# A change to a kernel

A Trainium2 kernel in raw Bass. Each change is traced through the code before it is run; then its result is given, and at the end why.

## The inputs

From the reference program:

~~~python
D_MODEL = 1024
BATCH = 1
SEQ = 512
DEPTH = 1
CHUNK = 64
LEFT_CHUNKS = 8
BAND = (LEFT_CHUNKS + 1) * CHUNK
N_HEADS = 8
HEAD_DIM = 64
D_ATTN = N_HEADS * HEAD_DIM
D_CONV = 512
CONV_K = 31
MAX_REL = 128
D_FF = 2816
FFN_CONV_K = 3
EPS = 1e-6
NEG_INF = -1e30
IN_WIDTHS = (D_ATTN, D_ATTN, D_ATTN, D_CONV, D_CONV, D_MODEL, D_MODEL)
D_IN = D_ATTN * 3 + D_CONV * 2 + D_MODEL * 2
N_MEM = 256
R_HEAD = 64
R_HEADS = D_MODEL // R_HEAD
R_WIDTH = R_HEADS * R_HEAD
R_LORA_W = 64
R_LORA_A = 64
R_LORA_G = 160
LNX_EPS = 64e-5
N_HEADS_2 = 16
N_KV = 4
N_HG = N_HEADS_2 // N_KV
CMP_BLOCK = 32
CMP_STRIDE = 16
CMP_HIDDEN = 256
SEL_BLOCK = 64
SEL_TOPK = 16
WINDOW = 512
Q_BLOCK = 32
FORCE_SCORE = 1e4
REL_BUCKETS = 32
REL_MAX_DIST = 128
CA_HEADS = 4
CA_HEAD_DIM = D_MODEL // CA_HEADS
CONV_W = 3
NORM_EPS = 1e-6
QK_EPS = 1e-6
RWKV_COLS = 3 * R_WIDTH + R_LORA_W + R_LORA_A + R_LORA_G
NSA_KV = N_KV * HEAD_DIM
NSA_COLS = N_HEADS_2 * HEAD_DIM + 6 * NSA_KV + 3 * N_HEADS_2
def setup_inputs(seed=0):
    out = dict(first_inputs(seed))
    for name, value in second_inputs(seed + 1).items():
        if name != "x":
            out[name + "_2"] = value
    return out
def setup_inputs(seed=0):
    import zlib
    import numpy as np
    out = dict(_drawn_inputs(seed))
    spreads = {}
    factors = {'b_ada': 2.892,
     'b_in': 7.749,
     'b_dw_conv': 7.42,
     'b_conv_ln': 8.0,
     'b_conv_o': 8.0,
     'b_dw_ffn': 8.0,
     'rel_bias_2': 64.0,
     'norm_mix_2': 4.876,
     'rwkv_w2_2': 23.049,
     'rwkv_a0_2': 4.537,
     'rwkv_kk_2': 64.0,
     'rwkv_ka_2': 8.0,
     'rwkv_lnx_w_2': 64.0,
     'rwkv_lnx_b_2': 64.0,
     'nsa_q_gain_2': 64.0,
     'nsa_k_gain_2': 64.0,
     'cmp_pe_k_2': 64.0,
     'cmp_pe_v_2': 29.672,
     'norm_cross_2': 33.752,
     'norm_mem_2': 39.551,
     'ca_q_gain_2': 38.569,
     'ca_k_gain_2': 43.718,
     'norm_ffn_2': 33.664,
     'ffn_conv_b_2': 47.088,
     'cmp_w1_k_2': 3.88,
     'cmp_w2_k_2': 3.86,
     'cmp_w1_v_2': 3.45,
     'cmp_w2_v_2': 2.901}
    for name, (base, spread) in spreads.items():
        noise = np.random.default_rng([zlib.crc32(name.encode()), seed]).standard_normal(out[name].shape)
        drawn = base * np.exp(spread * noise) if base else spread * noise
        out[name] = __import__('jax').numpy.asarray(drawn.astype(out[name].dtype))
    for name, factor in factors.items():
        out[name] = (out[name] * factor).astype(out[name].dtype)
    return out
~~~

## The kernel

This version passes the check below. Parts that the changes do not touch are left out, as marked.

~~~python
from collections import namedtuple
from contextlib import ExitStack
import numpy as np
import concourse.bass as bass
from concourse import mybir
ALU = mybir.AluOpType
ACT = mybir.ActivationFunctionType
F32 = mybir.dt.float32
F32R = mybir.dt.float32r
AX_X = mybir.AxisListType.X
P = 128
S = 512
D = 1024
DT = D // P
DH = 64
# ... lines 16 to 19 left out
CHUNK = 64
# ... lines 21 to 26 left out
HG = H2 // N_KV
# ... lines 28 to 34 left out
W_SLOTS = 4
# ... lines 36 to 42 left out
ADA_FIRST, ADA_LATE = 16, 32
# ... lines 44 to 48 left out
assert N_RING % W_SLOTS == 0 and N_RING + ADA_LATE == N_UNITS
# ... lines 50 to 52 left out
for _name, _n in STREAM:
    if _name in SPLIT:
        assert U0[_name] % S_SLOTS == 0
# ... lines 56 to 71 left out
CONSTS = [("ident", 128), ("ones", 128), ("blk", 128), ("strict_up", 64), ("incl_up", 64), ("up16", 64),
          ("lo16", 64), ("lo_off", 64), ("eye64", 64), ("scan", 512)]
K0 = {}
N_CONST = 0
for _name, _n in CONSTS:
    K0[_name] = N_CONST
# ... lines 78 to 115 left out
def build_program(nc, stream, cols, const, onehot, c_rows, x_t, mem_t, line1, table2, w2a2, g2, cmp_w2, out, scratch, rows):
    with ExitStack() as ctx:
        def sb(name, shape):
            return ctx.enter_context(nc.sbuf_tensor(name, shape, F32))
        def sem(name):
            return ctx.enter_context(nc.semaphore(name))
        X = sb("X", [P, DT, S])
        h_at = nc.sbuf_base
        H = sb("H", [P, DT, S])
# ... lines 125 to 127 left out
        CON = sb("CON", [P, N_CONST])
        SQ = sb("SQ", [P, 4, S])
        ST = sb("ST", [P, 2, S])
        MOD = sb("MOD", [P, 48])
        GM = sb("GM", [P, 5 * DT])
        OMU = sb("OMU", [P, 28])
        DEC = sb("DEC", [P, DT, S // CHUNK])
        GT = sb("GT", [P, S // P, 3 * H2])
        CW2 = sb("CW2", [P, 2, P + DH])
        TAB = sb("TAB", [BUCKETS, H2])
        SM = sb("SM", [P, 64])
        SEL = sb("SEL", [P, P])
# ... lines 140 to 146 stand in the diff
            width = dict(CONSTS)[name]
            return CON[lo:hi, K0[name]:K0[name] + (n or width)]
        s_prm = sem("params_loaded")
        s_x = sem("x_loaded")
        w_full = [sem(f"w_full{j}") for j in range(W_SLOTS)]
        unit_done = sem("unit_done")
        s_ev = sem("banks_read")
        s_act = sem("act_step")
        s_dve = sem("dve_step")
        s_pe = sem("pe_step")
        s_bar = sem("stage_end")
# ... lines 158 to 211 left out
        e_kk = sem("kk_ready")
        e_sq = sem("kk_squared")
        e_ss = sem("kk_summed")
        e_root = sem("kk_norm_ready")
        e_rp = sem("bonus_terms_ready")
        e_bs = sem("bonus_summed")
        e_done = sem("tile_prepared")
        c_pe = sem("chunk_products")
        c_act = sem("chunk_copies")
        c_dve = sem("chunk_vector_steps")
        q_pe = sem("state_products")
        q_act = sem("state_copies")
        q_dve = sem("state_vector_steps")
        s_sel = sem("selector_steps")
        n_rstd = sem("rstd_spread")
        n_h = sem("nsa_input_ready")
        n_hi = sem("nsa_input_high_ready")
        n_lo = sem("nsa_input_low_ready")
        r_mean = sem("rout_mean_ready")
        r_cent = sem("rout_centred")
        r_sqr = sem("rout_squared")
        r_var = sem("rout_squares_summed")
        r_root = sem("rout_deviation_ready")
        r_rec = sem("rout_reciprocal_ready")
        r_bon = sem("rout_bonus_biased")
        r_wide = sem("rout_reciprocal_spread")
# ... lines 238 to 246 left out
        class Steps:
            def __init__(self, s):
                self.s, self.n = s, 0
            def inc(self, ins):
                ins.then_inc(self.s, 1)
                self.n += 1
            def link(self, eng, ins):
                self.inc(ins)
# ... lines 255 to 258 left out
        def pe_unit(pe, stage, n, j, i, per, rhs, bank, ev_wait, lo=0):
# ... lines 260 to 264 left out
            for k, r in enumerate(rhs):
                last = nc.tensor.matmul(bank, W[:, slot, (lo + k) * P:(lo + k + 1) * P], r,
# ... lines 267 to 275 left out
        def act_project(act, stage, dst, n_units, bias=None, func=ACT.Identity, width=S):
            base = BASE[stage]
            u0 = U0[stage]
            with act.Fori(0, n_units // 4) as i:
                for j in range(4):
                    act.wait_ge(unit_done, 4 * i + (u0 + j + 1))
                    b = 0.0 if bias is None else PRM[:, bass.ds(C0[bias[0]] + bias[1] + j + 4 * i, 1)]
                    nc.scalar.activation(dst[:, 4 * i + j, 0:width], psum[j][:, 0:width], func, bias=b)\
                        .then_inc(s_ev, 1)
        def split_weights(pool, stage):
            n = dict(STREAM)[stage]
            u0, p0 = U0[stage], 2 * SPLIT0[stage]
            def one(j, i=None, per=1):
                u = u0 + j
                slot, half = u % W_SLOTS, u % S_SLOTS
                at = 0 if i is None else per * i
                pool.wait_ge(w_full[slot], 16 * (u // W_SLOTS + 1) + (0 if i is None else 16 * (per // W_SLOTS) * i))
                pool.wait_ge(unit_done, at + (u - S_SLOTS + 1))
                nc.gpsimd.tensor_tensor(WH[:, half, :], W[:, slot, :], ZERO[:, 0:1].to_broadcast([P, D]), ALU.add)\
                    .then_inc(s_split, 1)
                pool.wait_ge(s_split, 2 * at + (p0 + 2 * j + 1))
# ... lines 297 to 303 left out
        def pe_split(out_ap, stage, u, w, hi, lo, start, stop):
            w = slice(w * P, (w + 1) * P)
            w_hi, w_lo = WH[:, u % S_SLOTS, w], WL[stage][u % S_SLOTS][:, w]
            nc.tensor.matmul(out_ap, w_hi, hi, start=start, stop=False)
            nc.tensor.matmul(out_ap, w_hi, lo, start=False, stop=False)
            return nc.tensor.matmul(out_ap, w_lo, hi, start=False, stop=stop)
        def pe_unit_split(pe, stage, j, i, per, hi, lo, bank, ev_wait, first=0, ready=None):
# ... lines 311 to 314 left out
            for k in range(len(hi)):
                if ready is not None:
                    ready(k)
                last = pe_split(bank, stage, u, first + k, hi[k], lo[k], start=(k == 0), stop=(k == len(hi) - 1))
            return last
        def pe_project_split(pe, stage, hi, lo, n_units):
            e0 = BASE[stage].ev
            with pe.Fori(0, n_units // 4) as i:
                for j in range(4):
                    pe_unit_split(pe, stage, j, i, 4, hi, lo, psum[j][:, :], 4 * i + (e0 + j - 3)).then_inc(unit_done, 1)
# ... lines 325 to 330 left out
        def dve_norm_lo(dve, stage, hi, lo, shift=None):
            base = BASE[stage]
            for k in range(DT):
                dve.wait_ge(s_act, base.act + DT + 1 + k + 1)
                if shift is None:
                    ins = nc.vector.tensor_tensor(lo[k], H[:, k, :], hi[k], ALU.subtract)
                else:
                    ins = nc.vector.scalar_tensor_tensor(lo[k], H[:, k, :], shift[:, k:k + 1], hi[k], ALU.add,
                                                         ALU.subtract)
                ins.then_inc(s_dve, 1)
        def act_hi(act, hi, src):
            for k, dst in enumerate(hi):
                nc.scalar.activation(dst, src[k], ACT.Copy).then_inc(s_act, 1)
        def dve_lo(dve, first, hi, src, lo):
            for k, dst in enumerate(lo):
                dve.wait_ge(s_act, first + k + 1)
                nc.vector.tensor_tensor(dst, src[k], hi[k], ALU.subtract).then_inc(s_dve, 1)
        def pe_norm(pe, stage, n, width=S):
            base = BASE[stage]
            for k in range(n):
                pe.wait_ge(s_act, base.act + k + 1)
                nc.tensor.matmul(psum[7][:, 0:width], con("ones"), SQ[:, k % 4, 0:width],
# ... lines 353 to 369 left out
        def dve_norm(dve, stage, src, dst, gain, n, shift=None, width=S):
            base = BASE[stage]
            dve_rstd(dve, stage, n, width)
            for k in range(n):
                nc.vector.scalar_tensor_tensor(dst[:, k, 0:width], src[:, k, 0:width], gain[:, k:k + 1],
                                               ST[:, 0, 0:width], ALU.mult, ALU.mult).then_inc(s_dve, 1)
            if shift is not None:
                for k in range(n):
                    dve.wait_ge(s_dve, base.dve + 2 + k + 1)
                    nc.vector.tensor_scalar_add(dst[:, k, 0:width], dst[:, k, 0:width], shift[:, k:k + 1])
# ... lines 380 to 388 left out
        def pe_turn(pe, stage, blocks, split=False):
            base = BASE[stage]
            for b, four in enumerate(blocks):
# ... lines 392 to 395 left out
                for q, src in enumerate(four):
                    last = nc.tensor.transpose(psum[b % 4][:, q * P:(q + 1) * P], src, con("ident"))
                last.then_inc(s_pe, 1)
        def act_turn(act, stage, dsts):
            base = BASE[stage]
            for b, dst in enumerate(dsts):
                act.wait_ge(s_pe, base.pe + b + 1)
                n = dst.shape[-1] if len(dst.shape) == 2 else dst.shape[-1] * dst.shape[-2]
                src = psum[b % 4][:, 0:n]
                if len(dst.shape) == 3:
                    src = src.rearrange("p (a b) -> p a b", b=dst.shape[-1])
                nc.scalar.activation(dst, src, ACT.Copy).then_inc(s_act, 1)
        def dve_turn_lo(dve, stage, hi, lo):
            base = BASE[stage]
            for b, dst in enumerate(lo):
                dve.wait_ge(s_act, base.act + b + 1)
                nc.vector.tensor_tensor(dst, psum[b % 4][:, :], hi[b], ALU.subtract).then_inc(s_dve, 1)
        SCORE_BANK = (0, 1, 6)
        def pe_attend(pe, stage, units):
            a0 = BASE[stage].att
            n = len(units)
            for i in range(n + 3):
                if i < n:
# ... lines 419 to 421 left out
                    for c, (q, k) in enumerate(zip(u["q"], u["k"])):
# ... lines 423 to 425 left out
                if 2 <= i < n + 2:
# ... lines 427 to 431 left out
                    for b in range((u["nk"] + P - 1) // P):
                        w = min(P, u["nk"] - b * P)
                        out_t, in_t = psum[2 + j % 2][0:w, b * P:(b + 1) * P], PB3[:, j % 3, b * P:b * P + w]
                        if w == P:
                            last = nc.tensor.transpose(out_t, in_t, con("ident"))
                        else:
                            last = nc.tensor.matmul(out_t, in_t, con("ident"), start=True, stop=True)
                    last.then_inc(s_tr, 1)
                if i >= 3:
# ... lines 441 to 445 left out
                    for b, v in enumerate(u["v"]):
# ... lines 447 to 450 left out
        def dve_attend(dve, stage, units, steps):
            a0 = BASE[stage].att
            n = len(units)
            for i in range(n + 3):
                if i < n:
# ... lines 456 to 462 left out
                    if u["bias"] is None:
                        ins = nc.vector.tensor_scalar(buf, src, u["scale"], None, ALU.mult)
                    else:
                        ins = nc.vector.scalar_tensor_tensor(buf, src, u["scale"], u["bias"], ALU.mult, ALU.add)
                    ins.then_inc(s_sfree, 1)
# ... lines 468 to 473 left out
                if i >= 3:
# ... lines 475 to 490 left out
                    if u["add"]:
                        dve.wait_ge(s_of, a0 + j)
                        ins = nc.vector.scalar_tensor_tensor(u["out"], src, f, u["out"], ALU.mult, ALU.add)
                    else:
                        ins = nc.vector.tensor_scalar(u["out"], src, f, None, ALU.mult)
                    ins.then_inc(s_of, 1)
        def act_attend(act, stage, units):
            a0 = BASE[stage].att
            n = len(units)
            for i in range(n + 2):
# ... lines 501 to 509 left out
                if i >= 2:
# ... lines 511 to 517 left out
                    nc.scalar.activation(PT3[0:w, j % 2, 0:nb * P], psum[2 + j % 2][0:w, 0:nb * P], ACT.Copy)\
                        .then_inc(s_pt, 1)
        TURN, SUM = 3, 4
        def pe_pairs(pe, stage, units, blocks=None):
            a0, n = BASE[stage].pair, len(units)
            for i in range(n + SUM):
# ... lines 524 to 540 left out
                if i >= SUM:
                    j = i - SUM
                    u = units[j]
                    bank = psum[6 + u["pair"] % 2]
                    if u["first"]:
                        if u["pair"] >= 2:
                            for done in p_out:
                                pe.wait_ge(done, BASE_OUT[stage] + u["pair"] - 1)
# ... lines 549 to 561 left out
        def act_pairs(act, stage, units, out):
            a0, n = BASE[stage].pair, len(units)
            for i in range(n + SUM + 2):
                if TURN <= i < n + TURN:
# ... lines 566 to 570 left out
                    nc.scalar.activation(PT[stage][j % 2][0][:, 0:w], psum[4][:, 0:w], ACT.Copy).then_inc(p_pt[0], 1)
# ... lines 572 to 611 left out
        def pool_pairs(pool, stage, units):
            a0 = BASE[stage].pair
            for i, u in enumerate(units):
                pool.wait_ge(p_rec, a0 + i + 1)
                for c in range(2):
                    m = 16 + 2 * (i % 4) + c
                    p = PB[stage][i % 4][c][:, 0:u["nk"]]
                    if u["gate"] is None:
                        ins = nc.gpsimd.tensor_scalar(p, p, SM[:, m:m + 1], None, ALU.mult)
                    else:
                        ins = nc.gpsimd.tensor_scalar(p, p, SM[:, m:m + 1], u["gate"][c], ALU.mult, ALU.mult)
                    ins.then_inc(p_nrm, 1)
        def act_out1(act, pair):
            nc.scalar.activation(OT1P[0][pair], psum[6 + pair % 2][:, :], ACT.Copy).then_inc(p_out[0], 1)
# ... lines 626 to 629 left out
        def half_out2(pair, c):
            h = 2 * HG * (pair // HG) + HG * c + pair % HG
            lo = DH * (h % 2)
            return OT2[h // 2][lo:lo + DH, :], psum[6 + pair % 2][DH * c:DH * (c + 1), :]
        def act_out2(act, pair):
            nc.scalar.activation(*half_out2(pair, 0), ACT.Copy).then_inc(p_out[0], 1)
        def dve_out2(dve, pair):
            nc.vector.tensor_copy(*half_out2(pair, 1)).then_inc(p_out[1], 1)
        def pe_blocks(pe):
            for qi in range(S // P):
                for c in range(2):
                    for p in range(2):
                        for hg in range(HG):
                            lo = DH * c
                            at = (qi * 8 + HG * p + hg) % 16 * 32
# ... lines 645 to 653 left out
                        last = nc.tensor.transpose(psum[4 + 2 * c + p][:, qi * P:(qi + 1) * P], src, con("ident"))
# ... lines 655 to 737 left out
        def late_modulation(dve, n):
            for j in range(4):
                dve.wait_ge(late_full[j], 16 * (n + 1))
                at = ADA_FIRST + 4 * n + j
                nc.vector.scalar_tensor_tensor(AW[:, j, :], AW[:, j, :], 1.0, CB, ALU.mult, ALU.mult,
                                               accum_out=MOD[:, at:at + 1]).then_inc(s_late, 1)
        def act_mix(act, stage, per, bias_a, bias_b, y, hi):
# ... lines 745 to 749 left out
            def first_part(n):
                act.wait_ge(s_ev, e0 + n + 1)
                nc.scalar.activation(hi[n], y[n], ACT.Copy).then_inc(s_act, 1)
# ... lines 753 to 764 left out
        def dve_mix(dve, stage, per, y, bias, hi, lo):
# ... lines 766 to 771 left out
            def second_part(n):
                dve.wait_ge(s_act, a0 + n + 1)
                nc.vector.tensor_tensor(lo[n], y[n], hi[n], ALU.subtract).then_inc(s_dve, 1)
# ... lines 775 to 803 left out
        def act_up(act, stage, both):
            base = BASE[stage]
            e0, u0, c0, t0, g0 = base.ev, U0[stage], base.conv, base.tap, base.gelu
            w, b = ("w_dw_ffn", "b_dw_ffn") if both else ("ffn_conv", "ffn_conv_b")
            with act.Fori(0, FT // 2) as i:
                for j in range(2):
                    act.wait_ge(s_ev, 4 * i + (e0 + 2 * j - 2))
                    for h in range(2 if both else 1):
# ... lines 812 to 817 left out
                    t = SQ[:, 2 * j + (1 if both else 0), :]
                    nc.scalar.activation(t, t, ACT.Gelu_apprx_tanh if both else ACT.Silu).then_inc(s_gelu, 1)
                    act.wait_ge(s_prod, 2 * i + (base.prod + j + 1))
                    nc.scalar.activation(HIDS[0][:, 2 * i + j, :], SQ[:, 2 * j, :], ACT.Copy).then_inc(s_hi, 1)
        def dve_up(dve, stage, both):
            base = BASE[stage]
            e0, u0, c0, t0, g0, d0 = base.ev, U0[stage], base.conv, base.tap, base.gelu, base.dve
            w = "w_dw_ffn" if both else "ffn_conv"
            nh = 2 if both else 1
            with dve.Fori(0, FT // 2) as i:
                for j in range(2):
                    for h in range(nh):
                        off = FT * h
                        t, bank = SQ[:, 2 * j + h, :], psum[2 * j + h]
                        dve.wait_ge(s_tap, 2 * nh * i + (t0 + nh * j + h + 1))
                        nc.vector.scalar_tensor_tensor(t[:, 1:S], bank[:, 0:S - 1], taps(w, off + j, i, 1),
                                                       t[:, 1:S], ALU.mult, ALU.add).then_inc(s_dve, 1)
                    for h in range(nh):
                        off = FT * h
                        t, bank = SQ[:, 2 * j + h, :], psum[2 * j + h]
                        dve.wait_ge(s_dve, 2 * nh * i + (d0 + nh * j + h + 1))
                        ins = nc.vector.scalar_tensor_tensor(t[:, 2:S], bank[:, 0:S - 2], taps(w, off + j, i, 0),
                                                             t[:, 2:S], ALU.mult, ALU.add)
                    ins.then_inc(s_conv, 1)
                    dve.wait_ge(s_gelu, 2 * i + (g0 + j + 1))
                    if both:
# ... lines 844 to 868 left out
        def act_down(act, stage, dst):
            base = BASE[stage]
            act.wait_ge(unit_done, U0[stage] + FT)
            for n in range(0, DT, 2):
                nc.scalar.activation(dst[:, n, :], psum[n][:, :], ACT.Copy)
        def dve_down(dve, stage, dst):
            base = BASE[stage]
            dve.wait_ge(unit_done, U0[stage] + FT)
            for n in range(1, DT, 2):
                nc.vector.tensor_copy(dst[:, n, :], psum[n][:, :])
# ... lines 879 to 904 left out
        def dve_heads(dve, stage, src, n, group, gain, width, dim):
            base = BASE[stage]
            for t in range(0, n, 4):
# ... lines 908 to 915 left out
                for k in range(4):
                    ins = nc.vector.scalar_tensor_tensor(src[t + k], src[t + k], gain[t + k], SQ[:, k // group, 0:width],
                                                         ALU.mult, ALU.mult)
                    ins.then_inc(s_dve, 1 if k < 3 else 1 + 4 - 4 // group)
# ... lines 920 to 932 left out
        for name, at, stages in (("WL_A", 60, ("mix1", "mixo1", "up1", "down1", "cao", "up2", "down2")),
                                 ("WL_N", 36, ("nsa",)), ("WL_Q", 16, ("caq",))):
            whole = weights(at, name)
            WL.update(dict.fromkeys(stages, [whole[:, half, :] for half in range(S_SLOTS)]))
        halves = [rounded(at, 2, f"WL_C{at}").rearrange("p a b -> p (a b)") for at in (34, 26)]
        WL.update({"mix2": halves, "mixo2": halves})
# ... lines 939 to 941 left out
        def rlist(at, name):
            return [rtiles(a, 1, f"{name}{k}")[0] for k, a in enumerate(at)]
# ... lines 944 to 965 left out
        RT, AT, BT, KT = BIG[:, 0:8, :], BIG[:, 8:16, :], BIG[:, 16:24, :], BIG[:, 24:32, :]
# ... lines 967 to 972 left out
        YR = RT
# ... lines 974 to 1012 left out
        for pair in range(H2 // 2):
            p, hg = pair // HG, pair % HG
            for qi in range(S // P):
                nk = P * (qi + 1)
                for br, (keys, vcol) in enumerate(((KS, 0), (KW, N_KV * DH))):
# ... lines 1018 to 1026 left out
        def blocks2(pair, c):
            p, at = pair // HG, 32 * (pair % HG)
            g = 2 * p + c
            return VCT[at:at + N_CMP, g * DH:(g + 1) * DH], PCT[2 * p + c][at:at + N_CMP, :]
# ... lines 1031 to 1034 left out
                units3.append(dict(
                    q=[Q3[:, 2 * h + c, qi * P:(qi + 1) * P] for c in range(2)],
                    k=[K3[:, 2 * h + c, :] for c in range(2)], nk=N_MEM, bias=None, scale=(D // CA_HEADS) ** -0.5,
                    v=[VT3[:, b, h * 256:(h + 1) * 256] for b in range(2)],
                    out=O3[:, qi, h * 256:(h + 1) * 256], gate=None, add=False, guard=False))
        free = TMP + tiles(51, 2) + h_tiles + [SQ[:, k, :] for k in range(4)] + [ST[:, k, :] for k in range(2)]
        HANDED = [free[9 * p:9 * p + 9] for p in range(2)]
        ND, MD, MO, N2, M2, Rs, U0s, Us, TS = free[18:27]
        N4, M4, M8, F2, U1s, TN = ND, MD, N2, M2, Rs, U0s
        N_CH = S // CHUNK
        def pair3(ap):
# ... lines 1046 to 1064 stand in the diff
                XI, FT2 = HANDED[c % 2][6:8]
# ... lines 1066 to 1073 stand in the diff
                    pe.wait_ge(c_act, 11 * c + cop[n])
                operands = {
                    1: (b, a), 2: (a, b), 3: (k, a), 4: (b, r), 5: (k, r), 6: (b, eye()), 7: (k, eye()), 8: (v, eye()),
                    9: (loc(MD), loc(ND)),
                    10: (loc(ND), loc(MD)),
                    11: (loc(M2), loc(XI)),
                    12: (loc(M2), loc(N2)),
                    13: (loc(N2), loc(M2)),
                    14: (loc(M4), loc(XI)),
                    15: (loc(N4), loc(M4)),
                    16: (loc(M8), loc(XI)),
                    17: (loc(MO), loc(XI)),
# ... lines 1086 to 1137 stand in the diff
                            .then_inc(q_act, 1)
        def dve_rchunks(dve):
# ... lines 1140 to 1179 stand in the diff
        UK = U0["rkv"]
        EH = float(np.exp(-0.5))
        def pe_rprep(pe):
            pe.wait_ge(s_lora, 16)
            def sums(j):
                pe.wait_ge(e_sq, j + 1)
                nc.tensor.matmul(psum[5][:, :], con("blk"), SQ[:, 0, :], start=True, stop=True).then_inc(e_ss, 1)
                pe.wait_ge(e_rp, j + 1)
                nc.tensor.matmul(psum[6][:, :], con("blk"), SQ[:, 1, :], start=True, stop=True).then_inc(e_bs, 1)
            for j in range(DT):
                if j:
# ... lines 1191 to 1201 left out
        def act_rprep(act):
            sw, a, cs, ex, rt = TMP[0], TMP[1], TMP[2], TMP[3], TMP[4]
            for j in range(DT):
# ... lines 1205 to 1209 left out
                for q, dst in enumerate((KT, RT, RV)):
                    act.wait_ge(unit_done, UK + 3 * j + q + 1)
                    nc.scalar.activation(dst[:, j, :], psum[q][:, :], ACT.Copy, scale=OMU[:, 4 + 3 * j + q:5 + 3 * j + q])\
# ... lines 1213 to 1222 left out
        def dve_rprep(dve, steps):
# ... lines 1224 to 1226 left out
            for j in range(DT):
                k, r, v = KT[:, j, :], RT[:, j, :], RV[:, j, :]
                for q, dst in enumerate((k, r, v)):
                    dve.wait_ge(e_keep, 3 * j + q + 1)
                    V.scalar_tensor_tensor(dst[:, 1:S], psum[q][:, 0:S - 1], prm("mu", 4 + 3 * j + q), dst[:, 1:S],
# ... lines 1232 to 1235 left out
                steps.link(dve, V.tensor_tensor_scan(cs, con("scan"), sw, 0.0, ALU.mult, ALU.add))
# ... lines 1237 to 1244 left out
                V.tensor_copy(DEC[:, j, :], inc[:, CHUNK - 1:S:CHUNK])
# ... lines 1246 to 1253 left out
                V.scalar_tensor_tensor(AT[:, j, :], kk, -1.0, ex, ALU.mult, ALU.mult)
# ... lines 1255 to 1260 left out
        SQUARED_AT = {u: n for n, u in enumerate((0, 1, 2, 3, 6, 7, 8, 9, 12, 13, 16, 17))}
        SUMMED_AT, ROOTED_AT, INVERTED_AT = (4, 10, 18), (5, 11, 19), (6, 12)
        SPREAD_AT = {u: n for n, u in enumerate((8, 9, 10, 11, 13, 14, 15, 16))}
        VAR_AT = {u: j for j, u in enumerate((2, 3, 4, 5, 7, 8, 9, 10))}
        OUT_AT = 12
        def spread(bank, q, src):
            return nc.tensor.matmul(bank, SEL[32 * q:32 * q + 32, :], src[32 * q:32 * q + 32, :], start=True, stop=True)
        def pe_nsa(pe):
            base = BASE["nsa"]
            blk = con("blk")
            nc.tensor.matmul(psum[7][:, :], con("ones", lo=DH, hi=DH + 1), RROW, start=True, stop=True).then_inc(n_rstd, 1)
# ... lines 1272 to 1281 left out
            def head_spread(n, bank):
# ... lines 1283 to 1285 left out
                spread(psum[bank][:, :], n % 4, ST[:, n // 4 % 2, :]).then_inc(m_wide, 1)
            for u in range(20):
                pe_unit_split(pe, "nsa", u, 0, 0, *HNP, psum[u % 4][:, :], base.ev + u - 3,
                              ready=(lambda k: pe.wait_ge(n_lo, k + 1)) if u == 0 else None).then_inc(unit_done, 1)
                if u < 8:
                    if u:
                        pe.wait_ge(r_cent, u)
                    nc.tensor.matmul(psum[4][:, :], blk, RT[:, u, :], start=True, stop=True).then_inc(r_mean, 1)
# ... lines 1294 to 1318 left out
        def act_nsa(act):
            base = BASE["nsa"]
            for k in range(DT):
                act.wait_ge(n_h, k + 1)
                nc.scalar.activation(HNP[0][k], H[:, k, :], ACT.Copy).then_inc(n_hi, 1)
# ... lines 1324 to 1329 left out
            for u in range(20):
                act.wait_ge(unit_done, U0["nsa"] + u + 1)
                nc.scalar.activation(NSA[:, u, :], psum[u % 4][:, :], ACT.Copy).then_inc(s_ev, 1)
# ... lines 1333 to 1340 left out
                if 1 <= u <= 8:
# ... lines 1342 to 1344 left out
                    nc.scalar.activation(RSQ[(u - 1) % 2], RT[:, u - 1, :], ACT.Square).then_inc(r_sqr, 1)
# ... lines 1346 to 1351 left out
        def dve_nsa(dve):
# ... lines 1353 to 1367 left out
            def head_norm(n, bank):
# ... lines 1369 to 1371 left out
                V.scalar_tensor_tensor(tile, tile, gain, psum[bank][:, :], ALU.mult, ALU.mult).then_inc(m_app, 1)
            for u in range(20):
                if u < 8:
                    dve.wait_ge(r_mean, u + 1)
                    V.scalar_tensor_tensor(RT[:, u, :], psum[4][:, :], -1.0 / DH, RT[:, u, :], ALU.mult, ALU.add)\
# ... lines 1377 to 1385 left out
                if u >= OUT_AT:
                    j = u - OUT_AT
                    dve.wait_ge(r_wide, 2 * j + 2)
                    V.scalar_tensor_tensor(RT[:, j, :], RT[:, j, :], prm("lnx_w", j), psum[4][:, :], ALU.mult, ALU.mult)\
# ... lines 1390 to 1392 left out
                    V.tensor_tensor(RT[:, j, :], RT[:, j, :], BON[:, j, :], ALU.add).then_inc(r_add, 1)
                    dve.wait_ge(r_add, j + 1)
                    V.tensor_tensor(RT[:, j, :], psum[6][:, :], RT[:, j, :], ALU.mult).then_inc(r_out, 1)
# ... lines 1396 to 1398 left out
        block = ctx.enter_context(nc.Block())
        @block.sync
        def _(sp):
            sp.dma_start(PRM[:], cols[:, :]).then_inc(s_prm, 16)
            sp.dma_start(CON[:], const[:, :]).then_inc(s_prm, 16)
            for j in range(W_SLOTS):
                sp.dma_start(W[:, j, :], stream[j]).then_inc(w_full[j], 16)
            for lo, hi, skip in ((1, ADA_FIRST // W_SLOTS, 0), (ADA_FIRST // W_SLOTS, N_RING // W_SLOTS, ADA_LATE)):
                with sp.Fori(lo, hi) as i:
# ... lines 1408 to 1414 left out
        def _(pool):
# ... lines 1416 to 1427 left out
            pool.tensor_copy(line[:, 0:383], line[:, 383:384].to_broadcast([H1, 383])).then_inc(s_pool, 1)
# ... lines 1429 to 1436 left out
            pool.memset(BIAS1[0:CHUNK, :, S - CHUNK:S], NEG).then_inc(s_pool, 1)
# ... lines 1438 to 1470 left out
        def _(pe):
# ... lines 1472 to 1476 left out
            nc.tensor.matmul(psum[2][:, 0:P], BIG[:, 64, 0:P], con("blk"), start=True, stop=True).then_inc(s_sel, 1)
# ... lines 1478 to 1533 left out
            for kind in range(2):
                blk = (BLK, BLK_V)[kind]
                pe.wait_ge(s_blk, 1 + 2 * kind)
                for q in range(4):
                    slot = (U0["cmp"] + 4 * kind + q) % W_SLOTS
                    pe.wait_ge(w_full[slot], 16 * ((U0["cmp"] + 4 * kind + q) // W_SLOTS + 1))
# ... lines 1540 to 1598 left out
        def _(act):
# ... lines 1600 to 1636 left out
            for k in range(4):
                act.wait_ge(s_act, base.act + 5 + k + 1)
                nc.scalar.activation(CVP[0][k], CV[:, k, :], ACT.Copy).then_inc(s_act, 1)
# ... lines 1640 to 1661 left out
            for j in range(3):
                act.wait_ge(unit_done, U0["rlora"] + j + 1)
                nc.scalar.activation(ZL[:, j, :], psum[j][:, :], ACT.Copy, scale=OMU[:, j:j + 1]).then_inc(s_act, 1)
# ... lines 1665 to 1678 left out
            for g in range(N_KV):
                lo = DH * (g % 2)
# ... lines 1681 to 1683 left out
            for kind, dst in enumerate((HC, HV)):
                act.wait_ge(unit_done, U0["cmp"] + 4 * (kind + 1))
# ... lines 1686 to 1733 left out
        def _(dve):
# ... lines 1735 to 1746 left out
            def modulate(j, i=None):
# ... lines 1748 to 1752 left out
                at = MOD[:, j:j + 1] if i is None else MOD[:, bass.ds(W_SLOTS * i + j, 1)]
# ... lines 1754 to 1844 left out
            for g in range(N_KV):
                lo = DH * (g % 2)
# ... lines 1847 to 1857 left out
            for half in range(2):
                for g in range(N_KV):
                    lo = DH * (g % 2)
# ... lines 1861 to 1939 left out
def kernel(**inputs):
# ... lines 1941 to 1948 left out
    both = np.concatenate([panels(one["w_attn_o"]), panels(one["w_conv_o"])], 2)
# ... lines 1950 to 2006 left out
~~~

## The check

Each version is built for the chip and then run in the instruction-level simulator with its race detector on. The run must end, and the outputs must be finite and agree with the reference within bounds. A version can fail by a data race, a semaphore race, a deadlock, NaN or inf, wrong values, a read of memory that it has not written, or a refusal by the build. The simulator fills memory that was never written with NaN and refuses most reads of bytes that still belong to an earlier tile.

## Change 1, to the kernel above

~~~diff
--- before.py
+++ after.py
@@ -140,7 +140,8 @@
         big_at = nc.sbuf_base
         BIG = sb("BIG", [P, 68, S])
         HR = nc.alloc_sbuf_tensor_at("HR", [P, DT, S], F32R, offset=h_at)
-        psum = [ctx.enter_context(nc.psum_tensor(f"bank{b}", [P, S], F32)) for b in range(8)]
+        BANKS = ctx.enter_context(nc.psum_tensor("banks", [P, 8, S], F32))
+        psum = [BANKS[:, b, :] for b in range(8)]
         def prm(name, j=0, n=1):
             return PRM[:, C0[name] + j:C0[name] + j + n]
         def con(name, n=None, lo=0, hi=P):
@@ -1046,19 +1047,70 @@
             return ap.rearrange("p (j c) -> p j c", c=CHUNK)
         def mask3(name):
             return con(name).rearrange("p (j c) -> p j c", j=1).to_broadcast([P, DT, CHUNK])
+        HALF = DT // 2 * CHUNK
+        def halves(b):
+            return BANKS[:, b:b + 2, 0:HALF]
+        def halves4(b):
+            return halves(b).rearrange("p h (j c) -> p h j c", c=CHUNK)
+        def two_halves(ap):
+            return ap.rearrange("p (h n) -> p h n", h=2)
+        def two_halves4(ap):
+            return ap.rearrange("p (h j c) -> p h j c", h=2, c=CHUNK)
+        def mask4(name):
+            return con(name).rearrange("p (h j c) -> p h j c", h=1, j=1).to_broadcast([P, 2, DT // 2, CHUNK])
+        APART = [1, 6, 2, 7, 3, 8, 4, 5, 9, 10, 11, 12, 13, 14, 15, 16, 17, 18, 19]
+        AT_STEP = {n: k + 1 for k, n in enumerate(APART)}
+        BANK = {n: 2 * (k % 3) for k, n in enumerate(APART[:8])}
+        BANK.update({9: 4, 10: 5, 11: 0, 12: 1, 13: 2, 14: 3, 15: 4, 16: 5, 17: 0, 18: 1, 19: 2})
         def pe_rchunks(pe):
             def full(tile, c):
-                return lambda lo, j: tile[lo:lo + DH, j, c * CHUNK:(c + 1) * CHUNK]
+                return 0, lambda lo, j: tile[lo:lo + DH, j, c * CHUNK:(c + 1) * CHUNK]
             def loc(tile):
-                return lambda lo, j: tile[lo:lo + CHUNK, j * CHUNK:(j + 1) * CHUNK]
+                return 1, lambda lo, j: tile[lo:lo + CHUNK, j * CHUNK:(j + 1) * CHUNK]
             def eye():
-                return lambda lo, j: CON[lo:lo + DH, K0["ident"] + lo:K0["ident"] + lo + DH]
-            def products(done, bank, *pairs):
+                return 0, lambda lo, j: CON[lo:lo + DH, K0["ident"] + lo:K0["ident"] + lo + DH]
+            def half_of(time, lo, j):
+                return CHUNK - lo if time and j >= DT // 2 else lo
+            def product(out_ap, over_time, j, lo, lhs, rhs, start, stop):
+                (time, lhs), (time_r, rhs) = lhs, rhs
+                assert time == time_r
+                at, to = half_of(time, lo, j), half_of(over_time, lo, j)
+                return nc.tensor.matmul(out_ap[to:to + CHUNK, :], lhs(at, j), rhs(at, j), start=start, stop=stop)
+            def products(done, where, over_time, *pairs):
+                for k in range(DT // 2):
+                    for q, (lhs, rhs) in enumerate(pairs):
+                        for j in (k, k + DT // 2):
+                            for lo in (0, CHUNK):
+                                last = product(where(j), over_time, j, lo, lhs, rhs, start=(q == 0),
+                                               stop=(q == len(pairs) - 1))
+                last.then_inc(done, 1)
+            def mixed(done, over_time, turning, staying):
+                where = two_banks(6)
+                both = turning + staying if over_time else staying + turning
+                for k in range(DT // 2):
+                    j = k + DT // 2
+                    apart_from = psum[6][:, j * CHUNK:(j + 1) * CHUNK]
+                    for q, (lhs, rhs) in enumerate(both):
+                        for lo in (0, CHUNK):
+                            product(where(k), over_time, k, lo, lhs, rhs, start=(q == 0), stop=(q == len(both) - 1))
+                        if q < len(turning):
+                            for lo in (0, CHUNK):
+                                product(where(j), over_time, j, lo, *turning[q], start=(q == 0),
+                                        stop=(q == len(turning) - 1))
+                    for q, (lhs, rhs) in enumerate(staying):
+                        for lo in (0, CHUNK):
+                            last = product(apart_from, over_time, j, lo, lhs, rhs, start=(q == 0),
+                                           stop=(q == len(staying) - 1))
+                last.then_inc(done, 1)
+            def one_bank(b):
+                return lambda j: psum[b][:, j * CHUNK:(j + 1) * CHUNK]
+            def two_banks(b):
+                return lambda j: psum[b + 2 * j // DT][:, j % (DT // 2) * CHUNK:(j % (DT // 2) + 1) * CHUNK]
+            def squares(done, b, lhs, rhs):
                 for j in range(DT):
                     for lo in (0, CHUNK):
-                        for q, (lhs, rhs) in enumerate(pairs):
-                            last = nc.tensor.matmul(psum[bank][lo:lo + CHUNK, j * CHUNK:(j + 1) * CHUNK],
-                                                    lhs(lo, j), rhs(lo, j), start=(q == 0), stop=(q == len(pairs) - 1))
+                        last = nc.tensor.matmul(one_bank(b)(j)[lo:lo + CHUNK, :], lhs[1](lo, j), rhs[1](lo, j),
+                                                start=True, stop=True)
                 last.then_inc(done, 1)
             def apart(c, n):
                 r, a, b, k, v = (full(t, c) for t in (RT, AT, BT, KT, RV))
@@ -1066,8 +1118,8 @@
                 if n == 1 and c:
                     pe.wait_ge(c_act, 11 * c)
                     pe.wait_ge(c_dve, 10 * c)
-                vec = {7: 1, 8: 3, 9: 5, 10: 6, 11: 7, 14: 8, 16: 9, 17: 10}
-                cop = {11: 5, 12: 5, 13: 5, 14: 7, 15: 7, 16: 8, 19: 10}
+                vec = {7: 1, 8: 3, 5: 5, 11: 6, 13: 7, 14: 8, 16: 9, 17: 10}
+                cop = {3: 1, 4: 2, 9: 3, 11: 5, 14: 7, 16: 8, 19: 10}
                 if n in vec:
                     pe.wait_ge(c_dve, 10 * c + vec[n])
                 if n in cop:
@@ -1086,52 +1138,63 @@
                     18: (loc(XI), loc(MO)),
                     19: (loc(F2), loc(FT2)),
                 }
-                products(c_pe, (n - 1) % 6, operands[n])
+                if n <= 8:
+                    products(c_pe, two_banks(BANK[n]), True, operands[n])
+                else:
+                    squares(c_pe, BANK[n], *operands[n])
             def along(c, n):
                 AKT, RBT, RKT, Bt, Kt, Vt, XI, FT2, FT4 = HANDED[c % 2]
+                to = two_banks(6)
+                state = 0, loc(TS)[1]
                 if n == 1:
-                    pe.wait_ge(q_dve, 4 * c + 1)
-                    if c:
-                        pe.wait_ge(q_act, 3 * c)
-                    products(q_pe, 6, (full(AT, c), loc(TS)), (loc(AKT), loc(Vt)))
+                    pe.wait_ge(q_dve, 6 * c + 1)
+                    mixed(q_pe, True, [(full(AT, c), state)], [(loc(AKT), loc(Vt))])
                 elif n == 2:
                     pe.wait_ge(q_act, 3 * c + 1)
-                    products(q_pe, 7, (loc(XI), loc(Rs)))
+                    pe.wait_ge(q_dve, 6 * c + 2)
+                    products(q_pe, to, True, (loc(XI), loc(Rs)))
                 elif n == 3:
                     pe.wait_ge(q_act, 3 * c + 2)
                     pe.wait_ge(c_act, 11 * (c + 1))
-                    products(q_pe, 6, (loc(FT4), loc(U0s)))
+                    products(q_pe, to, True, (loc(FT4), loc(U0s)))
                 elif n == 4:
-                    pe.wait_ge(q_dve, 4 * c + 2)
-                    products(q_pe, 7, (loc(FT2), loc(U1s)))
+                    pe.wait_ge(q_dve, 6 * c + 3)
+                    products(q_pe, to, True, (loc(FT2), loc(U1s)))
                 elif n == 5:
-                    pe.wait_ge(q_dve, 4 * c + 3)
-                    products(q_pe, 6, (loc(TS), full(RT, c)), (loc(Us), loc(RBT)), (loc(Vt), loc(RKT)))
+                    pe.wait_ge(q_dve, 6 * c + 4)
+                    mixed(q_pe, False, [(loc(Us), loc(RBT)), (loc(Vt), loc(RKT))], [(state, full(RT, c))])
                 else:
-                    products(q_pe, 7, (loc(Bt), loc(Us)), (loc(Kt), loc(Vt)))
+                    pe.wait_ge(q_act, 3 * c + 3)
+                    pe.wait_ge(q_dve, 6 * c + 5)
+                    products(q_pe, to, False, (loc(Bt), loc(Us)), (loc(Kt), loc(Vt)))
             for c in range(N_CH + 1):
                 for kind, n in ORDER:
                     if kind == "apart" and c < N_CH:
                         apart(c, n)
                     if kind == "along" and c >= 1:
                         along(c - 1, n)
-        ORDER = [("apart", n) for n in range(1, 11)] + [
+        ORDER = [("apart", n) for n in APART[:10]] + [
             ("along", 1), ("apart", 11), ("apart", 12), ("apart", 13), ("along", 2), ("apart", 14), ("apart", 15),
             ("along", 3), ("apart", 16), ("along", 4), ("apart", 17), ("apart", 18), ("along", 5), ("apart", 19),
             ("along", 6)]
         def act_rchunks(act):
             for c in range(N_CH + 1):
                 Bt, Kt, Vt, XI, FT2, FT4 = HANDED[c % 2][3:]
-                copies = {6: (Bt, 5), 7: (Kt, 0), 8: (Vt, 1), 9: (N2, 2), 10: (M2, 3), 12: (N4, 5), 13: (M4, 0),
-                          15: (M8, 2), 17: (FT2, 4), 18: (F2, 5), 19: (FT4, 0)}
+                copies = {6: Bt, 7: Kt, 8: Vt, 9: N2, 10: M2, 12: N4, 13: M4, 15: M8, 17: FT2, 18: F2, 19: FT4}
                 for kind, n in ORDER:
                     if kind == "apart" and c < N_CH and n in copies:
-                        dst, bank = copies[n]
-                        act.wait_ge(c_pe, 19 * c + n)
-                        nc.scalar.activation(dst, psum[bank][:, :], ACT.Copy).then_inc(c_act, 1)
-                    if kind == "along" and c >= 1 and n in (1, 2):
-                        act.wait_ge(q_pe, 6 * (c - 1) + n)
-                        nc.scalar.activation((Rs, U0s)[n - 1], psum[5 + n][:, :], ACT.Copy).then_inc(q_act, 1)
+                        act.wait_ge(c_pe, 19 * c + AT_STEP[n])
+                        if n <= 8:
+                            ins = nc.scalar.activation(two_halves(copies[n]), halves(BANK[n]), ACT.Copy)
+                        else:
+                            ins = nc.scalar.activation(copies[n], psum[BANK[n]][:, :], ACT.Copy)
+                        ins.then_inc(c_act, 1)
+                    if kind == "along" and c >= 1 and n == 1:
+                        act.wait_ge(q_pe, 6 * (c - 1) + 1)
+                        nc.scalar.activation(Rs, psum[6][:, :], ACT.Copy).then_inc(q_act, 1)
+                    if kind == "along" and c >= 1 and n == 2:
+                        act.wait_ge(q_pe, 6 * (c - 1) + 2)
+                        nc.scalar.activation(two_halves(U0s), halves(6), ACT.Copy).then_inc(q_act, 1)
                     if kind == "along" and c >= 1 and n == 5:
                         act.wait_ge(q_pe, 6 * (c - 1) + 5)
                         nc.scalar.activation(RT[:, :, (c - 1) * CHUNK:c * CHUNK], pair3(psum[6][:, :]), ACT.Copy)\
@@ -1140,40 +1203,48 @@
             nc.vector.memset(TS, 0.0).then_inc(q_dve, 1)
             for c in range(N_CH + 1):
                 AKT, RBT, RKT, Bt, Kt, Vt, XI, FT2, FT4 = HANDED[c % 2]
-                def masked(dst, bank, mask):
-                    nc.vector.tensor_tensor(pair3(dst), pair3(psum[bank][:, :]), mask3(mask), ALU.mult).then_inc(c_dve, 1)
+                def masked(dst, n, mask):
+                    nc.vector.tensor_tensor(two_halves4(dst), halves4(BANK[n]), mask4(mask), ALU.mult).then_inc(c_dve, 1)
                 for kind, n in ORDER:
                     if kind == "apart" and c < N_CH:
                         if n in (1, 2, 3, 4, 5, 11, 14, 16):
-                            dve.wait_ge(c_pe, 19 * c + n)
+                            dve.wait_ge(c_pe, 19 * c + AT_STEP[n])
                         if n == 1:
-                            masked(ND, 0, "up16")
+                            masked(ND, 1, "up16")
                         if n == 2:
-                            masked(MD, 1, "lo16")
-                            masked(MO, 1, "lo_off")
+                            masked(MD, 2, "lo16")
+                            masked(MO, 2, "lo_off")
                             dve.wait_ge(c_dve, 10 * c + 1)
                             nc.vector.tensor_tensor(pair3(XI), pair3(ND), mask3("eye64"), ALU.add).then_inc(c_dve, 1)
                         if n == 3:
-                            masked(AKT, 2, "strict_up")
+                            masked(AKT, 3, "strict_up")
                         if n == 4:
-                            masked(RBT, 3, "incl_up")
+                            masked(RBT, 4, "incl_up")
                         if n == 5:
-                            masked(RKT, 4, "incl_up")
+                            masked(RKT, 5, "incl_up")
                         if n in (11, 14, 16):
                             dve.wait_ge(c_dve, 10 * c + {11: 4, 14: 8, 16: 9}[n])
-                            nc.vector.tensor_tensor(XI, psum[(n - 1) % 6][:, :], XI, ALU.add).then_inc(c_dve, 1)
+                            nc.vector.tensor_tensor(XI, psum[BANK[n]][:, :], XI, ALU.add).then_inc(c_dve, 1)
                     if kind == "along" and c >= 1:
-                        if n in (3, 4, 6):
+                        if n != 2:
                             dve.wait_ge(q_pe, 6 * (c - 1) + n)
+                        if n == 1:
+                            dve.wait_ge(q_act, 3 * (c - 1) + 1)
+                            nc.vector.tensor_tensor(Rs[:, HALF:S], psum[7][:, 0:HALF], Rs[:, HALF:S], ALU.add)\
+                                .then_inc(q_dve, 1)
                         if n == 3:
                             dve.wait_ge(q_act, 3 * (c - 1) + 2)
-                            nc.vector.tensor_tensor(U1s, psum[6][:, :], U0s, ALU.add).then_inc(q_dve, 1)
+                            nc.vector.tensor_tensor(two_halves(U1s), halves(6), two_halves(U0s), ALU.add).then_inc(q_dve, 1)
                         if n == 4:
-                            dve.wait_ge(q_dve, 4 * (c - 1) + 2)
-                            nc.vector.tensor_tensor(Us, psum[7][:, :], U1s, ALU.add).then_inc(q_dve, 1)
+                            dve.wait_ge(q_dve, 6 * (c - 1) + 3)
+                            nc.vector.tensor_tensor(two_halves(Us), halves(6), two_halves(U1s), ALU.add).then_inc(q_dve, 1)
+                        if n == 5:
+                            y = RT[:, DT // 2:DT, (c - 1) * CHUNK:c * CHUNK]
+                            dve.wait_ge(q_act, 3 * (c - 1) + 3)
+                            nc.vector.tensor_tensor(y, pair3(psum[7][:, 0:HALF]), y, ALU.add).then_inc(q_dve, 1)
                         if n == 6:
-                            nc.vector.tensor_tensor(TN, psum[7][:, :], TS, ALU.add).then_inc(q_dve, 1)
-                            dve.wait_ge(q_dve, 4 * (c - 1) + 4)
+                            nc.vector.tensor_tensor(two_halves(TN), halves(6), two_halves(TS), ALU.add).then_inc(q_dve, 1)
+                            dve.wait_ge(q_dve, 6 * (c - 1) + 6)
                             nc.vector.tensor_tensor(pair3(TS), pair3(TN),
                                                     DEC[:, :, c - 1:c].to_broadcast([P, DT, CHUNK]), ALU.mult)\
                                 .then_inc(q_dve, 1)
~~~

### Trace

1. Hunks.
- Hunk 1: eight PSUM tensors become one `BANKS` [P, 8, S], and `psum[b]` is a view of it.
- Hunk 2: helpers, `APART`, `AT_STEP`, `BANK`, `half_of`, `products`, `mixed`, `squares`.
- Hunk 3: new `vec` and `cop` wait tables.
- Hunk 4: `apart` uses bank pairs for n ≤ 8, `along` uses banks 6 and 7, q_dve goes to 6 per chunk, ACT copies change.
- Hunk 5: DVE reads bank pairs and gains adds at along 1 and along 5.

2. Banks. n=1→0,1; 6→2,3; 2→4,5; 7→0,1; 3→2,3; 8→4,5; 4→0,1; 5→2,3; then 9→4, 10→5, 11→0, 12→1, 13→2, 14→3, 15→4, 16→5, 17→0, 18→1, 19→2. `BANKS` is 8 × 2 KiB, the whole PSUM partition. Each DVE instruction has one PSUM input. `halves4` has four dims including the partition dim.

3. Counts per chunk. c_dve: ND 1, MD 2, MO 3, XI 4, AKT 5, RBT 6, RKT 7, XI adds 8, 9, 10. c_act: Bt 1, Kt 2, Vt 3, N2 4, M2 5, N4 6, M4 7, M8 8, FT2 9, F2 10, FT4 11. q_dve: memset 1, then 6c+2 (Rs add), +3 (U1s), +4 (Us), +5 (y), +6 (TN), +7 (TS). q_act: Rs 1, U0s 2, RT 3. These agree with 10, 11, 6 and 3.

4. Bank reuse in `apart`.
- 7 (0,1) waits dve 1, the read of n=1. 3 (2,3) waits act 1, the Bt copy. 8 (4,5) waits dve 3, the MO read. 4 (0,1) waits act 2, the Kt copy. 5 (2,3) waits dve 5, the AKT read.
- 9 (bank 4) waits act 3, the Vt copy; MD and ND are covered by dve 3. 10 (bank 5) is covered the same way.
- 11 (bank 0) waits dve 6 (RBT read, XI ≥ 4) and act 5 (M2). 12 (bank 1) follows it. 13 (bank 2) waits dve 7, the RKT read.
- 14 (bank 3) waits dve 8 and act 7. 15 (bank 4) needs the N2 copy (act 4), N4 and M4: act 7. 16 (bank 5) waits act 8 and dve 9.
- 17 (bank 0) waits dve 10, past the read at 8. 18 (bank 1) needs the N4 copy, act 6. 19 (bank 2) waits act 10.
- The next chunk opens on `11 * c` and `10 * c`. No ACT and DVE reader share one of these banks at once.

5. SBUF aliases. ACT writes N4=ND and M4=MD after c_pe steps 12 and 13, beyond PE's reads at 9 and 10. DVE's read of ND (dve 4) precedes PE's n=11 wait on dve 6. M8=N2 follows step 15 and F2=M2 follows step 18. DVE writes AKT of chunk c into the set last read by along(c−2), which PE issued in the previous round, before the c_pe increments DVE waits on. The Trainium skill, "PSUM — Partial Sum Buffer", states that matmuls start and complete in program order, which closes this.

6. Banks 6 and 7 in `along`.
- n=1 waits 6c+1, the TS write. That write follows `wait_ge(q_dve, 6*(c-1)+6)`, so TN's read of both banks is complete.
- The dropped `q_act ≥ 3c` wait is implied, since the previous along 6 waited `3 * c + 3`.
- ACT copies bank 6 to Rs. DVE waits q_act 1, then adds bank 7.
- n=2 waits act 1 and dve +2. n=3 waits act 2, the U0s copy. n=4 waits +3, n=5 waits +4, n=6 waits act 3 and dve +5.
- U1s=Rs is written after q_pe 3, past PE's read at n=2. TN=U0s is written after DVE waited +3 for the U1s add.
- Are the operands from `apart` ready for along 1? The previous round waited dve 10 and act 10, covering AKT, Vt, XI, FT2; FT4 has `11 * (c + 1)`.
- ACT overwrites the RT chunk after q_pe 5. n=4 and 5 of `apart` read it a round earlier.

7. Deadlock? In round c, PE's along 1 needs TS from the previous round's end. DVE's along 1 sits after RKT and needs ACT's Rs, which needs only q_pe 1. apart 11 and 13 need dve 6 and 7, both ahead of along 1 in DVE order. along 5's y needs ACT's RT copy, queued after FT2 and F2 (steps 17, 18, already issued). apart 19 needs act 10, queued before that copy. For c=8 only the along steps run. No cycle appears.

8. Layout. Time-partitioned tiles are swapped between halves for j ≥ 4.
- `products` with `over_time` True and feature operands: at=lo, to=64−lo. All of n=1..8 are stored swapped.
- The masks apply alike to both halves: the old code used one [P, 64] constant for both heads.
- `squares` works at lo→lo on swapped tiles and stays swapped.
- along 1: `full(AT)` with `state` (both 0) goes to swapped; AKT·Vt has at=to=swapped. For j ≥ 4 the first lands in bank 7 columns 0:256, the second in bank 6 columns 256:512. Rs sums them.
- along 5: output unswapped; Us·RBT and Vt·RKT read swapped into bank 7, state·RT goes to bank 6's upper columns, and y adds them.
- along 6 returns TS to the feature layout, matching DEC. `two_halves` column h·256 + n equals j·64 + col.

9. Written bits. The same PSUM page says a start clears the bits of the bank over the quadrants it writes. In along 6, for one k: q=0 starts bank 6 and bank 7 on both partition halves, and q=1 accumulates. No second start hits that bank × quadrant between them. In `mixed`, `where(k)` finishes all of `both` in bank 6 before `apart_from` starts, and bank 7's group has only its own start. Later starts clear bits and leave data intact. Every column read of banks 6 and 7 is written in that step.

10. Row tiles into one bank × quadrant. The PSUM page warns that two TensorE writes from different row tiles of one tiling mode into one bank × quadrant at the same time collide.
- along 1: bank 6 partitions 0:64 receive rows 0:64 from `where(k)` in both pairs, and `apart_from` has at=to. Bank 7 partitions 0:64 receive rows 64:128 only.
- along 5: `where(k)` has at=to=lo. Bank 7 gets at=64−lo, to=lo. `apart_from` has at=to=lo.
- Within each step the mapping is therefore fixed per bank × quadrant.
- Across steps it flips. Bank 7 flips between along 1 and 2, along 4 and 5, all behind reader waits. Banks 1 (n=12), 3 (n=14) and 5 (n=10) flip after waits on dve 6, dve 7/8 and act 3. At a chunk's start, banks 1, 3, 5 flip back behind `11 * c` and `10 * c`.
- Lines of neighbouring stages are left out.

11. Weighing. No missing wait, cycle or layout mismatch follows from the printed lines. The riskiest new access is n=10's write into bank 5 from a flipped row tile. It has no wait of its own and is closed by `cop` entry `9: 3`, the Vt copy of banks 4 and 5. Residual risk lies in the builder's handling of crossed tile positions and two-bank reads. The forecast is a pass.

Verdict before the run: it passes the check (chance of passing: 77 in 100).

### Result

The version passed the check. It also gave the right result on a Trainium2 chip.

## Why change 1 passed

A near version failed with a data race:

~~~text
PsumBankConflict: PSUM bank conflict (core 0): DVE READ(banks) and the earlier Activation READ(banks) both use PSUM bank 6, partitions 0-31, and nothing orders them: the earlier instruction is Activation instruction #412 and engine DVE is only synchronized with Activation instructions through #409.
Prior Instruction I-11972 : ACT Activation wait:S[state_products]>=1 out=[dt.float32@SQ_set+1024:[[2048, 128], [1, 256]]] in=[dt.float32@banks_set+3072:[[4096, 128], [1, 256]], 0, 1, 0] func=ActivationFunctionType.Copy  update:S[state_copies]++1
[cut]
~~~

From that version to this one (the hunks that bear on the fault; one other is left out):

~~~diff
--- before.py
+++ after.py
@@ -1193,5 +1192,5 @@
                     if kind == "along" and c >= 1 and n == 1:
                         act.wait_ge(q_pe, 6 * (c - 1) + 1)
-                        nc.scalar.activation(Rs[:, 0:HALF], psum[6][:, 0:HALF], ACT.Copy).then_inc(q_act, 1)
+                        nc.scalar.activation(Rs, psum[6][:, :], ACT.Copy).then_inc(q_act, 1)
                     if kind == "along" and c >= 1 and n == 2:
                         act.wait_ge(q_pe, 6 * (c - 1) + 2)
@@ -1199,6 +1198,6 @@
                     if kind == "along" and c >= 1 and n == 5:
                         act.wait_ge(q_pe, 6 * (c - 1) + 5)
-                        nc.scalar.activation(RT[:, 0:DT // 2, (c - 1) * CHUNK:c * CHUNK], pair3(psum[6][:, 0:HALF]),
-                                             ACT.Copy).then_inc(q_act, 1)
+                        nc.scalar.activation(RT[:, :, (c - 1) * CHUNK:c * CHUNK], pair3(psum[6][:, :]), ACT.Copy)\
+                            .then_inc(q_act, 1)
         def dve_rchunks(dve):
             nc.vector.memset(TS, 0.0).then_inc(q_dve, 1)
@@ -1231,7 +1230,5 @@
                             dve.wait_ge(q_pe, 6 * (c - 1) + n)
                         if n == 1:
-                            dve.wait_ge(q_dve, 6 * (c - 1) + 1)
-                            nc.vector.tensor_copy(Rs[:, HALF:S], psum[6][:, HALF:S]).then_inc(q_both, 1)
-                            dve.wait_ge(q_both, 2 * (c - 1) + 1)
+                            dve.wait_ge(q_act, 3 * (c - 1) + 1)
                             nc.vector.tensor_tensor(Rs[:, HALF:S], psum[7][:, 0:HALF], Rs[:, HALF:S], ALU.add)\
                                 .then_inc(q_dve, 1)
@@ -1244,6 +1241,5 @@
                         if n == 5:
                             y = RT[:, DT // 2:DT, (c - 1) * CHUNK:c * CHUNK]
-                            nc.vector.tensor_copy(y, pair3(psum[6][:, HALF:S])).then_inc(q_both, 1)
-                            dve.wait_ge(q_both, 2 * (c - 1) + 2)
+                            dve.wait_ge(q_act, 3 * (c - 1) + 3)
                             nc.vector.tensor_tensor(y, pair3(psum[7][:, 0:HALF]), y, ALU.add).then_inc(q_dve, 1)
                         if n == 6:
~~~

The tightest place is the split sum of `along` 1 and 5: `mixed` leaves the lower half in `psum[6][:, 0:HALF]`, the `apart_from` sums in the upper columns of bank 6, and the turning sums in `psum[7][:, 0:HALF]`. In this version ACT alone reads bank 6 at those steps: `activation(Rs, psum[6][:, :], ACT.Copy)` and the full `RT` copy. DVE reads only bank 7, and adds after `dve.wait_ge(q_act, 3 * (c - 1) + 1)` and `+ 3`, which order its read of `Rs` and `y` behind ACT's write.

The near version split bank 6 between two engines. ACT copied columns `0:HALF`; the message shows I-11972 at `banks_set+3072` (6 × 512) for 256 columns, after `state_products` ≥ 1. DVE's reader is likely `tensor_copy(Rs[:, HALF:S], psum[6][:, HALF:S])`, whose waits on `q_pe` and `q_dve` carried nothing from that ACT instruction.

The rule comes from the Trainium skill, "PSUM — Partial Sum Buffer": two engines on one bank × quadrant at once collide, read against read and at disjoint columns too. The message agrees. The same pairing at `n == 5` would likely have conflicted next (not run).

The trace in hindsight. Step 6 decided it: it traced that ACT copies bank 6 and DVE waits on q_act 1 before adding bank 7, and that along 6 waits on `3 * c + 3` and `6 * c + 5`. The check "No ACT and DVE reader share one of these banks at once" was stated in step 4 for banks 0 to 5, not for 6 and 7, where the near version failed; step 11 ranked n=10's write into bank 5 as riskiest instead. Step 10 noted left-out lines without guessing. The build and the chip run settle the doubts on crossed tile positions and two-bank reads.

To carry over. When a change splits a result across PSUM columns or banks and gives the evacuation to both ScalarE and VectorE, list each step's readers per bank × quadrant: two engines on one need a semaphore between them, even for reads of disjoint columns.
